# A change to a kernel

A Trainium2 kernel in Tile. Each change is traced through the code before it is run; then its result is given, and at the end why.

## The inputs

From the reference program:

~~~python
D_MODEL = 1024
BATCH = 1
SEQ = 2048
DEPTH = 1
CHUNK = 64
MEM_LEN = 256
FOX_HEADS = 8
FOX_HEAD_DIM = 64
FOX_WIDTH = FOX_HEADS * FOX_HEAD_DIM
POOL_WIDTH = D_MODEL - FOX_WIDTH
POOL_WINDOWS = (2, 4, 8, 16)
POOL_GROUPS = len(POOL_WINDOWS)
POOL_GROUP_DIM = POOL_WIDTH // POOL_GROUPS
IN_COLS = 3 * FOX_WIDTH + POOL_WIDTH + FOX_HEADS
MEM_HEADS = 4
MEM_HEAD_DIM = 128
MEM_WIDTH = MEM_HEADS * MEM_HEAD_DIM
D_FF = ((-(-8 * D_MODEL // 3) + 255) // 256) * 256
Q_BLOCK = 128
EPS = 1e-6
kernel_name = "fox_pool_hybrid_encoder"
_drawn_inputs = setup_inputs
def setup_inputs(seed: int = 0) -> dict:
    key = jax.random.key(seed)
    ks = jax.random.split(key, 24)
    f32 = jnp.float32
    D = D_MODEL
    def nrm(k, shape, fan_in):
        return jax.random.normal(k, shape, f32) * (fan_in ** -0.5)
    def gain(k, shape):
        return 1.0 + 0.05 * jax.random.normal(k, shape, f32)
    return {
        "x": jax.random.normal(ks[0], (BATCH, SEQ, D), f32),
        "mem": jax.random.normal(ks[1], (BATCH, MEM_LEN, D), f32),
        "g_mix": gain(ks[2], (DEPTH, D)),
        "w_in": nrm(ks[3], (DEPTH, D, IN_COLS), D),
        "b_forget": 3.0 + 0.5 * jax.random.normal(ks[4], (DEPTH, FOX_HEADS), f32),
        "g_q_fox": gain(ks[5], (DEPTH, FOX_HEAD_DIM)),
        "g_k_fox": gain(ks[6], (DEPTH, FOX_HEAD_DIM)),
        "w_pool": nrm(ks[7], (DEPTH, POOL_GROUPS, POOL_GROUP_DIM, POOL_GROUP_DIM), POOL_GROUP_DIM),
        "pool_scale": gain(ks[8], (DEPTH, POOL_WIDTH)),
        "w_out": nrm(ks[9], (DEPTH, D, D), D),
        "g_mem_q": gain(ks[10], (DEPTH, D)),
        "g_mem_kv": gain(ks[11], (DEPTH, D)),
        "w_mem_q": nrm(ks[12], (DEPTH, D, MEM_WIDTH), D),
        "w_mem_kv": nrm(ks[13], (DEPTH, D, 2 * MEM_WIDTH), D),
        "g_q_mem": gain(ks[14], (DEPTH, MEM_HEAD_DIM)),
        "g_k_mem": gain(ks[15], (DEPTH, MEM_HEAD_DIM)),
        "w_mem_out": nrm(ks[16], (DEPTH, MEM_WIDTH, D), MEM_WIDTH),
        "g_ffn": gain(ks[17], (DEPTH, D)),
        "w_gate_up": nrm(ks[18], (DEPTH, D, 2 * D_FF), D),
        "w_down": nrm(ks[19], (DEPTH, D_FF, D), D_FF),
    }
def setup_inputs(seed=0):
    import zlib
    import numpy as np
    out = dict(_drawn_inputs(seed))
    spreads = {}
    factors = {'g_q_fox': 6.075,
     'g_k_fox': 5.966,
     'g_mem_q': 8.0,
     'g_mem_kv': 8.0,
     'g_q_mem': 8.0,
     'g_k_mem': 8.0,
     'g_ffn': 8.0}
    for name, (base, spread) in spreads.items():
        noise = np.random.default_rng([zlib.crc32(name.encode()), seed]).standard_normal(out[name].shape)
        drawn = base * np.exp(spread * noise) if base else spread * noise
        out[name] = __import__('jax').numpy.asarray(drawn.astype(out[name].dtype))
    for name, factor in factors.items():
        out[name] = (out[name] * factor).astype(out[name].dtype)
    return out
~~~

## The kernel

This version passes the check below. Parts that the changes do not touch are left out, as marked.

~~~python
from contextlib import ExitStack
import concourse.bass as bass
import concourse.tile as tile
from concourse import mybir
from concourse.masks import make_identity
from concourse._compat import with_exitstack
F32 = mybir.dt.float32
F32R = mybir.dt.float32r
AF = mybir.ActivationFunctionType
ALU = mybir.AluOpType
AX = mybir.AxisListType
PSUM = bass.MemoryType.PSUM
DRAM = bass.MemoryType.DRAM
P = 128
S = 2048
D = 1024
KD = D // P
NT = S // P
H = 8
DH = 64
FOXW = H * DH
POOLW = D - FOXW
NG = 4
MEM = 256
MH = 4
MW = MH * P
# ... lines 27 to 30 left out
QKVF = 3 * FOXW + H
ZB = QKVF // 4
@with_exitstack
def block_kernel(ctx: ExitStack, tc: tile.TileContext, x, xT, memT, cols, rows, w_qkvf, w_p, w_pool, w_out,
                 w_mem_q, w_mem_kv, w_mem_out, w_gu, w_down, g_ffn_row, out):
# ... lines 36 to 38 left out
    act, dve, pool, pe, sp = nc.scalar, nc.vector, nc.gpsimd, nc.tensor, nc.sync
    def opened(stack, name, bufs=1, **kw):
        return stack.enter_context(tc.tile_pool(name=name, bufs=bufs, reuse_waits="tile", **kw))
    def f(ap):
        return ap.bitcast(F32)
    def sub_hi(lo, src, hi, eng=None):
        (eng or dve).tensor_tensor(out=lo, in0=src, in1=f(hi), op=ALU.subtract)
    def mm3(ps, st, mv, first, last, goes_on=False):
        (sh, sl), (mh, ml) = st, mv
# ... lines 48 to 50 left out
    def rsqrt(outp, ms, inv_n=None):
        if inv_n is not None:
            pool.tensor_scalar(out=ms, in0=ms, scalar1=inv_n, scalar2=EPS, op0=ALU.mult, op1=ALU.add)
        else:
            pool.tensor_scalar(out=ms, in0=ms, scalar1=EPS, scalar2=None, op0=ALU.add)
        n = ms.shape[-1]
        pool.tensor_tensor(out=outp, in0=ms, in1=mhalf[:, :n], op=ALU.pow)
    cst = opened(ctx, "cst")
    dr = opened(ctx, "dr", space=DRAM)
# ... lines 60 to 62 left out
    sp.dma_start(rowt[:], rows.partition_broadcast(P))
    g_mix, g_mem_q, g_mem_kv = (colt[:, 8 * i:8 * i + 8] for i in range(3))
    pscale, gq_mem, gk_mem = colt[:, 24:28], colt[:, 28:29], colt[:, 29:30]
    gqf, gkf, bfor = rowt[:, 0:64], rowt[:, 64:128], rowt[:, 128:136]
    pinv = rowt[:, 136:200].rearrange("p (g t) -> p g t", g=NG)
# ... lines 68 to 73 left out
    gffn = cst.tile([P, KD], F32, name="gffn")
    sp.dma_start(gffn[:], g_ffn_row.rearrange("(k p) -> p k", p=P))
    mhalf = cst.tile([P, 16], F32, name="mhalf")
    pool.memset(mhalf[:], -0.5)
    gqs = cst.tile([P, 2, DH], F32, name="gqs")
    dve.tensor_scalar(out=gqs[:, 0, :], in0=gqf, scalar1=-(DH ** -0.5), scalar2=None, op0=ALU.mult)
    dve.tensor_copy(gqs[:, 1, :], gkf)
    gqm = cst.tile([P, 1], F32, name="gqm")
# ... lines 82 to 88 stand in the diff
    mkvd = dr.tile([4, P, 1024], F32, name="mkvd")
    catT = [dr.tile([FOXW, 512], F32, name=f"catT{n}") for n in range(4)]
    poolT = [dr.tile([POOLW, 512], F32, name=f"poolT{n}") for n in range(4)]
    osum = {f"t{n}": dr.tile([P, 4, 512], F32, name=f"wo_t{n}") for n in range(1, 5)}
    h1d = [dr.tile([P, D], F32, name=f"h1d{n}") for n in range(NT)]
    h2d = [dr.tile([P, D], F32, name=f"h2d{n}") for n in range(NT)]
    xTk = xT.rearrange("(k p) t -> p k t", p=P)
    B = 256
    hps = ExitStack()
    hpa = opened(hps, "hpa")
    def slab(n, pl=None, dt=F32):
        n = ("qs", "kh", "kl", "cb")[n]
        return (pl or hpa).tile([P, S], dt, tag=n, name=n, bufs=1)
    pd = [dr.tile([P, NG, 512], F32, name=f"pd{n}") for n in range(4)]
    rstdd = [dr.tile([P, 4], F32, name=f"rstdd{n}") for n in range(4)]
    xstack, lstack = ExitStack(), ExitStack()
    zp = opened(lstack, "zp")
    jp = opened(lstack, "jp")
    xp = opened(xstack, "xp", side="right")
    class Slots:
        def __init__(self, pl, shape, name, n):
            self.pl, self.shape, self.name = pl, shape, name
            self.free = list(range(n))
        def take(self, dt):
            n = self.free.pop(0)
# ... lines 114 to 125 stand in the diff
        while len(xlow) > 4:
            xsl.free.append(xlow.pop(0))
        tiles = []
        for q in qs:
            n, raw = xsl.take(F32)
            sp.dma_start(raw[:], src[:, 2 * q:2 * q + 2, b * B:(b + 1) * B])
            tiles.append((n, raw))
        return tiles
    def x_split(tiles, part=None, qs=range(4)):
        for q in qs:
# ... lines 136 to 138 left out
            if part is not None:
                sq = part.v if q == 0 else zp.tile([P, 4, P], F32, tag="st", name="sq", bufs=4)[:].rearrange("p a c -> p (a c)")
# ... lines 141 to 143 left out
            m, lo = xsl.take(F32R)
            sub_hi(lo[:], raw[:], hi[:])
            xsl.free.append(n)
            xlow.append(m)
            tiles[q] = hi, lo
    def x_part(tiles, k):
        return tuple(t_[:, k % 2] for t_ in tiles[k // 2])
    def x_parts(tiles):
        return tuple(zip(*(x_part(tiles, k) for k in range(KD))))
    def split_gain(hi, lo, raw, gain):
        act.activation(hi, raw, AF.Copy, scale=gain)
        dve.scalar_tensor_tensor(out=lo, in0=raw, scalar=gain, in1=f(hi), op0=ALU.mult, op1=ALU.subtract)
    def split(hi, lo, raw, gain=None, eng=None):
        if gain is None:
            act.copy(hi, raw)
            sub_hi(lo, raw, hi, eng)
        else:
            split_gain(hi, lo, raw, gain)
    tt = lambda o, a_, b_, op, e_=dve: e_.tensor_tensor(out=o, in0=a_, in1=b_, op=op)
    cdr = cd[:].rearrange("(h i) t -> h (i t)", h=H)
    def load_values(h):
# ... lines 165 to 181 stand in the diff
        was = ExitStack()
# ... lines 183 to 191 stand in the diff
        THIRDS = [slice(n * QKVF // 3, (n + 1) * QKVF // 3) for n in range(3)]
        def load_w_in(k):
            if k < KD - 1:
                w_raw[k] = wsl.take(F32)
                sp.dma_start(w_raw[k][1][:], w_qkvf[k * P:(k + 1) * P, :])
            else:
# ... lines 198 to 200 left out
        def split_w_in(k):
            whi[k] = wa.tile([P, QKVF], F32R, tag=f"wh{k}", name=f"wh{k}", bufs=1)
            wlo[k] = wsl.take(F32R)[1]
            if k < KD - 1:
                split(whi[k][:], wlo[k][:], w_raw[k][1][:], g_mix[:, k:k + 1])
                wsl.free.append(w_raw[k][0])
            else:
                for s, cs in zip(w_raw[k], THIRDS):
                    split(whi[k][:, cs], wlo[k][:, cs], s.t[:, :cs.stop - cs.start], g_mix[:, k:k + 1])
                    s.free()
# ... lines 211 to 213 left out
        def split_w_p(k):
            split(wph[k], wpl[k], wp_raw[k].v, g_mix[:, k:k + 1])
            wp_raw[k].free()
        def project_p(hs, ls, zs, ks, gs=range(NG)):
            per = NG // len(zs)
            for k, g in ([(k, g) for k in ks for g in range(NG)] if per == 1 else
                         [(k, g) for g in gs for k in ks]):
                mm3(zs[g // per][:, g % per], (wph[k][:, g * P:(g + 1) * P], wpl[k][:, g * P:(g + 1) * P]),
                    (hs[k], ls[k]), k == 0, k == KD - 1)
        msx2 = small([P, NT, 2], "msx2")
        msx = small([P, NT], "msx")
        rows_in = {}
        def load_rows(i):
            rows_in[i] = [Slot() for _ in range(2)]
            for a, s in enumerate(rows_in[i]):
                sp.dma_start(s.v, x[i * P:(i + 1) * P, a * TB:(a + 1) * TB])
        def square_rows(i):
            for a, s in enumerate(rows_in.pop(i)):
                act.activation(s.v, s.v, AF.Square, scale=1.0 / 32.0, accum_out=msx2[:, i, a:a + 1])
                s.free()
        def row_stats(T):
            qs_ = slice(4 * T, 4 * T + 4)
            tt(msx[:, qs_], msx2[:, qs_, 0], msx2[:, qs_, 1], ALU.add, pool)
            rsqrt(rstd[:, qs_], msx[:, qs_])
            sp.dma_start(rstdd[T][:], rstd[:, qs_])
        NB = S // B
        places = [slab(n, dt=F32R) for n in range(4)]
        for k in range(KD):
            wph[k], wpl[k] = (places[2 * c + k // 4][:, k % 4 * 512:(k % 4 + 1) * 512] for c in range(2))
        def keep_p(b, zs, i):
            st = stage("pst")
            st2 = st[:].rearrange("p a c -> p (a c)").rearrange("p (a c) -> p a c", a=2)
            if len(zs) == NG:
# ... lines 247 to 252 left out
        for q in range(4):
            xt += x_load(0, qs=(q,))
# ... lines 255 to 257 left out
        zs = [zpp.tile([P, 2, B], F32, tag="z", name="zp", bufs=4) for _ in range(NG)]
        for k in range(KD):
            if k % 2 == 0:
                x_split(xt, qs=(k // 2,))
# ... lines 262 to 265 left out
        stores = [keep_p(0, zs, i) for i in range(2)]
        xt = nxt_raw
        for b in range(1, NB):
            hs, ls = x_parts(xt)
            nxt_raw = x_load((b + 1) % NB)
            load_w_in(b)
            for s_ in stores:
                s_()
            zs = [zpp.tile([P, 2, B], F32, tag="z", name="zp", bufs=4) for _ in range(2)]
            if b >= 2:
                load_rows(b - 2)
            project_p(hs, ls, zs, range(KD), (0, 1))
            split_w_in(b - 1)
            x_split(nxt_raw)
            stores = [keep_p(b, zs, 0)]
            project_p(hs, ls, zs, range(KD), (2, 3))
            if b >= 2:
                square_rows(b - 2)
            stores.append(keep_p(b, zs, 1))
            xt = nxt_raw
        split_w_in(NB - 1)
        row_stats(0)
        for s_ in stores:
            s_()
        def project(i, j, hs, ls, ns):
            zps = {n: zpp.tile([P, ZB], F32, tag="z", name="zps", bufs=4) for n in ns}
            ts = slice(j * P, (j + 1) * P)
            for n in ns:
                sl = slice(n * ZB, (n + 1) * ZB)
                for k in range(KD):
                    mm3(zps[n][:], (hs[k][:, ts], ls[k][:, ts]), (whi[k][:, sl], wlo[k][:, sl]), k == 0, k == KD - 1)
            return zps
        def scaled(i, zps):
            z = slab(i % 2)
            for n in zps:
                act.activation(z[:, n * ZB:(n + 1) * ZB], zps[n][:], AF.Copy, scale=rstd[:, i:i + 1])
            return z
        def normed_heads(i, z):
            vq = slab(3)
            vr = vq[:, :1024].bitcast(F32R).rearrange("p (h a d) -> p h a d", h=H, a=2)
            zv = z[:, 1024:1536].rearrange("p (h d) -> p h d", h=H)
            act.copy(vr[:, :, 0, :], zv)
            sub_hi(vr[:, :, 1, :], zv, vr[:, :, 0, :])
            sp.dma_start(vd[:, :, i, :].rearrange("h p c -> p h c"), vq[:, :1024].rearrange("p (h c) -> p h c", h=H))
            dve.tensor_tensor(out=fl[:, :, i], in0=z[:, 1536:1544], in1=bfor, op=ALU.add)
            qn = vq[:, 1024:]
            qf = qn.rearrange("p (h d) -> p h d", d=DH)
            act.activation(qn, z[:, :1024], AF.Square, scale=0.125)
            ms = small([P, 2 * H], "zms", 2)
            dve.tensor_reduce(out=ms[:], in_=qf, axis=AX.X, op=ALU.add)
            rq = small([P, 2 * H], "zrq", 2)
            rsqrt(rq[:], ms[:])
            return z, qn, rq
        def split_heads(z, qn, rq):
            qf = qn.rearrange("p (h d) -> p h d", d=DH)
            qa = qn.rearrange("p (a h d) -> p a h d", a=2, h=H)
            dve.tensor_tensor(out=qf, in0=z[:, :1024].rearrange("p (h d) -> p h d", d=DH),
                              in1=rq[:].unsqueeze(2).to_broadcast([P, 2 * H, DH]), op=ALU.mult)
            dve.tensor_tensor(out=qa, in0=qa, in1=gqs[:].unsqueeze(2).to_broadcast([P, 2, H, DH]),
                               op=ALU.mult)
            zr = slab(2, dt=F32R)[:].rearrange("p (h a d) -> p h a d", h=2 * H, a=2)
            act.copy(zr[:, :, 0, :], qf)
            sub_hi(zr[:, :, 1, :], qf, zr[:, :, 0, :])
            return zr
        def to_heads(i, zr, qs):
            for q in qs:
                st = stage("st")
                tp = tpp.tile([P, 4, P], F32, tag="tp", name="tp", bufs=3)
                for e in range(4):
# ... lines 335 to 341 stand in the diff
            sp.dma_start(raw.v.rearrange("p (g c) -> p g c", g=NG), w_pool.rearrange("g c d -> c g d"))
            wpool.extend(Slot(F32R) for _ in range(2))
            split(wpool[0].v, wpool[1].v, raw.v)
            raw.free()
        def window_load(g, T):
            if g == 0:
                rbs[T] = Slot()
                sp.dma_start(rbs[T].v, rstdd[T].rearrange("t q -> (t q)").partition_broadcast(P))
            s = Slot()
            sp.dma_start(s.t[:, HIS:], pd[T][:, g])
            return s
        quad = lambda v: v.rearrange("p (k c) -> p k c", k=4)
        def window(g, T, s):
            pT = s.t
            tt(quad(pT[:, HIS:]), quad(pT[:, HIS:]), rbs[T].v.rearrange("p (t q) -> p q t", q=4), ALU.mult)
            if g == NG - 1:
                rbs.pop(T).free()
            if T == 0:
                dve.memset(pT[:, :HIS], 0.0)
            else:
                dve.tensor_copy(pT[:, :HIS], tails[g][:])
            if T < NTB - 1:
                dve.tensor_copy(tails[g][:], pT[:, TB:])
            cur = s
            for st in range(g + 1):
                sh = 1 << st
                lead = 2 * sh - 1
                nx = Slot()
                tt(nx.t[:, lead:], cur.t[:, lead:], cur.t[:, lead - sh:HIS + TB - sh], ALU.add)
                if cur is not s:
                    cur.free()
                cur = nx
            if T == 0:
                fix = small([P, HIS], "fix")
                tt(fix[:], cur.t[:, HIS:2 * HIS], pinv[:, g], ALU.mult)
                tt(fix[:], fix[:], pT[:, HIS:2 * HIS], ALU.subtract)
            mixed = pT[:, HIS:]
            dve.scalar_tensor_tensor(out=mixed, in0=cur.t[:, HIS:], scalar=1.0 / (2 << g), in1=mixed,
                                     op0=ALU.mult, op1=ALU.subtract)
            if T == 0:
                dve.tensor_copy(pT[:, HIS:2 * HIS], fix[:])
            cur.free()
            mh, ml = Slot(F32R), Slot(F32R)
            split(mh.v, ml.v, mixed)
            s.free()
            return mh, ml
        def pooled(g, T, mx):
            ps = one_bank()
            gs = slice(g * P, (g + 1) * P)
            mm3(ps[:], (wpool[0].v[:, gs], wpool[1].v[:, gs]), tuple(m.v for m in mx), True, True)
            for m in mx:
                m.free()
            po = Slot()
            def rest():
                act.activation(po.v, ps[:], AF.Copy, scale=pscale[:, g:g + 1])
                pool.dma_start(poolT[T][g * P:(g + 1) * P, :], po.v)
                po.free()
            return rest
        def out_sums_load(n):
            k, cs = n // 2, slice(n % 2 * B, (n % 2 + 1) * B)
            r = [Slot() for _ in range(3)]
            for c in range(2):
                r0 = c * FOXW + k * P
                sp.dma_start(r[c].v.rearrange("p (a c) -> p a c", a=2),
                             w_out[r0:r0 + P, :].rearrange("p (a c) -> p a c", a=2)[:, :, cs])
            return r
        def out_sums(n, r):
            k, cs = n // 2, slice(n % 2 * B, (n % 2 + 1) * B)
            b11, b12 = r[0].v[:, :B], r[0].v[:, B:]
            b21, b22 = r[1].v[:, :B], r[1].v[:, B:]
            t3 = r[2].v[:, :B]
            tt(t3, b22, b12, ALU.subtract)
            tt(b12, b12, b11, ALU.subtract)
            tt(b22, b22, b12, ALU.subtract)
            tt(b21, b21, b22, ALU.subtract)
            for nm, v in (("t3", t3), ("t1", b12), ("t2", b22), ("t4", b21)):
                pool.dma_start(osum[nm][:, k, cs], v)
            for s in r:
                s.free()
        def cumulated():
            HN = H * NT
            sa, sb = Slot(), Slot()
            cp = [sa.t[:, n * HN:(n + 1) * HN] for n in range(4)] + [sb.t[:, :HN]]
            utri, e, mn = cp[:3]
            tots, car = (t_.rearrange("p (h i) -> p h i", h=H) for t_ in cp[3:])
            pool.affine_select(out=utri, in_=ones[:], pattern=[[1, P]], compare_op=ALU.is_ge, fill=0.0, base=0,
                               channel_multiplier=-1)
            pool.memset(cp[4], 0.0)
            yield
            flv = fl[:].rearrange("p h i -> p (h i)")
            dve.tensor_scalar(out=mn, in0=flv, scalar1=0.0, scalar2=None, op0=ALU.min)
            dve.scalar_tensor_tensor(out=e, in0=mn, scalar=2.0, in1=flv, op0=ALU.mult, op1=ALU.subtract)
            act.activation(e, e, AF.Exp)
            act.activation(e, e, AF.Ln, bias=ones[:, 0:1], scale=1.0)
            yield
            dve.tensor_tensor(out=e, in0=mn, in1=e, op=ALU.subtract)
            yield
            tot = one_bank()
            pe.matmul(tot[:, :HN], lhsT=ones[:], rhs=e, start=True, stop=True)
            dve.tensor_copy(cp[3], tot[:, :HN])
            for i in range(1, NT):
                pool.tensor_tensor(out=car[:, :, i:i + 1], in0=car[:, :, i - 1:i], in1=tots[:, :, i - 1:i], op=ALU.add)
            yield
            loc = one_bank()
            pe.matmul(loc[:, :HN], lhsT=utri, rhs=e, start=True, stop=True)
            dve.tensor_tensor(out=e, in0=loc[:, :HN], in1=cp[4], op=ALU.add)
            yield
            ctp = one_bank()
            pe.transpose(ctp[:, :P], e, ident[:])
            dve.tensor_copy(mn, ctp[:, :P])
# ... lines 452 to 476 stand in the diff
                if k == 0:
                    kvb[a, m] = zpp.tile([P, MW], F32, tag="z", name=f"kv{m}{a}", bufs=4)
# ... lines 479 to 489 stand in the diff
            for j in range(2):
# ... lines 491 to 543 stand in the diff
            for c in range(2):
                pe.matmul(ssp[:, m:m + 1], lhsT=mpart.v[:, c * B + m * P:c * B + (m + 1) * P], rhs=ones[:, 0:1], start=c == 0,
# ... lines 546 to 573 stand in the diff
        mks, msk = ([Slot() for _ in range(2)] for _ in range(2))
        heads_of = lambda v: v.rearrange("p (h d) -> p h d", h=MH)
        for m in range(2):
            act.activation(mks[m].v, kvb[0, m][:], AF.Copy, scale=mr[:, m:m + 1])
# ... lines 578 to 584 stand in the diff
        for m in range(2):
            ms = small([P, MH], "mkms", 2)
            dve.tensor_reduce(out=ms[:], in_=heads_of(msk[m].v), axis=AX.X, op=ALU.add)
            rk.append(small([P, MH], "mkr", 2))
            rsqrt(rk[m][:], ms[:], 1.0 / P)
        split_kv(12)
        kv(10)
        split_kv(13)
        kv(11)
        for m in range(2):
            tt(heads_of(mks[m].v), heads_of(mks[m].v), rk[m][:].unsqueeze(2).to_broadcast([P, MH, P]), ALU.mult)
        split_kv(14)
        kv(12)
        split_kv(15)
        kv(13)
        mkv = [kvp.tile([P, 1024], F32R, name=f"mkv{n}") for n in range(4)]
        mkh, mkl = (t_[:].rearrange("p (h m) -> p h m", h=MH) for t_ in mkv[:2])
        mvh, mvl = (t_[:].rearrange("p (m c) -> p m c", m=2) for t_ in mkv[2:])
        for m in range(2):
# ... lines 604 to 606 left out
            ms_ = slice(m * P, (m + 1) * P)
            split_gain(mkh[:, :, ms_], mkl[:, :, ms_], tp[:], gk_mem)
        for n in range(14, 16):
            kv(n)
        for n in range(2):
            pool.dma_start(mkvd[n], f(mkv[n][:]))
        for m in range(2):
# ... lines 614 to 627 stand in the diff
        sp.dma_start(raw, src[i // 4][:, i % 4 * P:(i % 4 + 1) * P].rearrange("(k p) t -> p k t", p=P))
    def load_first_pair():
        v = hp.tile([P, NT, P], F32R, tag="v", name="v", bufs=2)
        raw = [f(v[:, 4 * n:4 * n + 4]) for n in range(2)]
        lo = hp.tile([P, 4, P], F32R, tag="cm", name="x12l", bufs=3)
        hi = hp.tile([P, 4, P], F32R, tag="cm", name="x12h", bufs=3)
# ... lines 634 to 636 left out
        first_pair["x12"] = hi[:], lo[:]
        return raw
    def split_first_pair(raw):
        first_pair["raw"] = [r.rearrange("p k t -> p (k t)") for r in raw]
        for r, nm in zip(raw, ("x11", "x12")):
            hi, lo = first_pair[nm]
            act.copy(hi, r)
# ... lines 644 to 651 stand in the diff
        aps = opened(c0, "aps", space=PSUM)
        due = []
        def later(n, fn):
            due.append([n, fn])
        def tick():
            for e_ in due:
# ... lines 658 to 661 left out
        def score_items(unit):
            h, b = unit["u"]
            qs, kh, kl, cb, v = unit["head"]
            unit["l"] = l = tpool.tile([P, 4, 2], F32, tag="l", name="l", bufs=4)
            pool.memset(l[:], 0.0)
            unit["rows"] = []
            for q in range(4):
# ... lines 669 to 671 left out
                unit["rows"].append(s)
                cm = hp.tile([P, 512], F32, tag="cm", name="cm", bufs=3)
                w_ = (q + 1) * P
                pool.affine_select(out=cm[:, :w_], in_=cb[:, 512 * b:512 * b + w_], pattern=[[-1, w_]],
                                   compare_op=ALU.is_ge, fill=BIG, base=q * P, channel_multiplier=1)
                mx = tpool.tile([P, 5], F32, tag="mx", name="mx", bufs=8)
                for c in range(b + 1):
                    w = min(512, n - 512 * c)
                    wn = max(256, w)
                    cs = slice(512 * c, 512 * c + w)
                    ps = sps.tile([P, 512], F32, tag="s", name="sps", bufs=3)
                    for a, kk in enumerate((kh, kl)):
                        pe.matmul(ps[:, :wn], lhsT=qs[:, i * P:(i + 1) * P], rhs=kk[:, 512 * c:512 * c + wn],
                                  start=(a == 0), stop=(a == 1))
                    dve.tensor_tensor_reduce(out=s[:, cs], in0=ps[:, :w], in1=(cm[:, :w] if c == b else cb[:, cs]),
                                             scale=1.0, scalar=BIG, op0=ALU.add, op1=ALU.min, accum_out=mx[:, c:c + 1])
                    if c == b:
                        ng = mx[:, 4:5] if b else mx[:, 0:1]
                        if b:
                            later(3, lambda mx=mx, ng=ng: dve.tensor_reduce(out=ng, in_=mx[:, :b + 1], axis=AX.X,
                                                                             op=ALU.min))
                        def expo(s=s, l=l, q=q, ng=ng, n=n, g=0):
                            w2 = min(1024, n - 1024 * g)
                            sl = slice(1024 * g, 1024 * g + w2)
# ... lines 696 to 701 left out
        def inverse(unit):
            h, b = unit["u"]
            l = unit["l"]
            li = tpool.tile([P, 4], F32, tag="li", name="li", bufs=8)
# ... lines 706 to 709 left out
        def inverse_back(unit):
            h, b = unit["u"]
            unit["lb"] = lbs = tpool.tile([DH, 512], F32, tag="lbs", name="lbs", bufs=3)
            sp.dma_start(lbs[:], ld[4 * h + b].rearrange("t q -> (t q)").partition_broadcast(DH))
# ... lines 714 to 725 left out
        def value_items(unit):
# ... lines 727 to 732 left out
            def weighted(j, qa, ph, pl):
                for pm in (ph, pl):
# ... lines 735 to 743 left out
            for j in range(nk):
# ... lines 745 to 749 left out
                ph = tpool.tile([P, 512], F32R, tag="ph", name="ph", bufs=5)
                pl = tpool.tile([P, 512], F32R, tag="pl", name="pl", bufs=5)
                if qa < q0:
                    for t_ in (ph, pl):
                        pool.memset(f(t_[:, qa * P:q0 * P]), 0.0)
                sl = slice(q0 * P, 512)
                nchunk[0] += 1
                lag = LAG
                if nchunk[0] % SHARE == 0 and 0 < j < nk - 4:
                    lag += 2
                    pf = tpool.tile([P, 512], F32, tag="pf", name="pf", bufs=2)
                    act.copy(pf[:], tp[:])
                    pool.tensor_tensor(out=ph[:], in0=pf[:], in1=ones[:, 0:1].to_broadcast([P, 512]), op=ALU.mult)
                    sub_hi(pl[:], pf[:], ph[:], pool)
                else:
                    act.copy(ph[:, sl], tp[:, sl])
                    sub_hi(pl[:, sl], tp[:, sl], ph[:, sl])
                wait.append([lag, (j, qa, ph, pl)])
# ... lines 768 to 773 left out
        heads = {0: (*head0, v0)}
        units = [dict(u=(h, b)) for h in range(H) for b in range(NT // 4)]
        def halves(pl):
            t_ = [slab(n, pl, F32R) for n in range(4)]
            return [(t_[n // 4][:, n % 4 * 512:(n % 4 + 1) * 512], t_[2 + n // 4][:, n % 4 * 512:(n % 4 + 1) * 512])
                        for n in range(8)]
        def load_out_quarters():
            parts = halves(hpa)
            for n, (hi, lo) in enumerate(parts):
                ob[("b11", "b21")[n // 4], n % 4] = hi, lo
                def load(n=n, hi=hi, lo=lo):
                    raw = spool.tile([P, 512], F32, tag="s0", name="wor", bufs=4)
                    sp.dma_start(raw[:], w_out[n * P:(n + 1) * P, :512])
                    later(14, lambda: split(hi, lo, raw[:], eng=pool))
                later(4 + 4 * n, load)
        def load_out_sums():
            parts = halves(hpb)
            for c in range(4):
                nm = ("t2", "t1")[c // 2]
                raw = spool.tile([P, 1024], F32, tag="s1", name="wos", bufs=4)
                sp.dma_start(raw[:].rearrange("p (k c) -> p k c", k=2), osum[nm][:, 2 * (c % 2):2 * (c % 2) + 2])
                for n in range(2 * c, 2 * c + 2):
                    ob[nm, n % 4] = hi, lo = parts[n]
                    later(11 + 3 * n, lambda hi=hi, lo=lo, v=raw[:, n % 2 * 512:(n % 2 + 1) * 512]: split(hi, lo, v))
# ... lines 798 to 804 stand in the diff
                elif h + 1 == H and b == 3:
                    load_out_quarters()
                un["head"] = heads[h]
                yield from score_items(un)
            raw = load_first_pair()
            later(9, lambda: split_first_pair(raw))
# ... lines 811 to 814 left out
        with in_order(EN.DVE, EN.Activation, EN.SP):
            sg, vg = all_scores(), all_values()
            lead, more = 0, True
            while True:
                if more and lead < LEAD:
                    n = next(sg, None)
                    more = n is not None
                    lead += more
                else:
                    n = next(vg, None)
                    if n is None:
# ... lines 826 to 830 left out
    def turn(bank, src, n, hi, lo, gain=None):
        for q in range(0, n, 4):
# ... lines 833 to 835 left out
            if gain is None:
                act.copy(hi(q), tp[:])
                sub_hi(lo(q), tp[:], hi(q))
            else:
                act.activation(hi(q), tp[:], AF.Copy, scale=gain)
                dve.scalar_tensor_tensor(out=lo(q), in0=tp[:], scalar=gain, in1=f(hi(q)), op0=ALU.mult,
                                         op1=ALU.subtract)
    FT = 512
    hTd = [dr.tile([KD, P, FT], F32, name=f"hTd{n}") for n in range(S // FT)]
    actd = [[dr.tile([P, FT], F32, name=f"act{t}b{n}") for n in range(S // FT)] for t in range(NF)]
    SLABS = ("s2", "s1", "x11", "x12")
    NK = NF // 2
    wsum = [{f"t{n}": dr.tile([P, FT], F32, name=f"wt{n}k{k}") for n in range(1, 5)} for k in range(NK)]
    act_sum = [[{f"s{n}": dr.tile([P, FT], F32, name=f"as{n}k{k}p{p_}") for n in range(1, 5)} for k in range(NK)]
               for p_ in range(2)]
    late_d = {op: [dr.tile([P, FT], F32, name=f"{op}d{j}") for j in range(4)] for op in ("s3", "s4")}
    ops = {}
    def slab_op(op):
        n = SLABS.index(op)
        hi, lo = (slab(2 * (n % 2) + c, (hpa, hpb)[n // 2], F32R) for c in range(2))
        ops[op] = [(hi[:, j * FT:(j + 1) * FT], lo[:, j * FT:(j + 1) * FT]) for j in range(4)]
    def token_ops(ps_, j, raw, names, eng=dve):
# ... lines 858 to 861 left out
        def put(nm, v):
            if nm in names:
                split(*ops[nm][j], v)
            elif nm in late_d:
# ... lines 866 to 895 left out
        raw = pl.tile([P, KD, 2, P], F32, tag=tag, name="graw", bufs=2 if tag == "v" else 1)
# ... lines 897 to 944 left out
    def tile_place(i, pl):
        h1s[i] = (f(pair_place(7)[:]).rearrange("p a c -> p (a c)") if i % 6 == 2 else
                  pl.tile([P, D], F32, tag=f"h1{i % 6}", name="h1", bufs=1)[:])
# ... lines 948 to 958 left out
    def transposed(src, n, hi, lo, gain=None, bank=tp_bank):
# ... lines 960 to 1131 left out
    with mstack, ExitStack() as c0:
# ... lines 1133 to 1141 left out
        def weights_tm(pm, pTh, pTl, j):
            ts = slice(j * P, (j + 1) * P)
# ... lines 1144 to 1158 left out
        def mem_out(i, h1, mo, a):
            ts = slice((i % 2) * P, (i % 2 + 1) * P)
            as_ = slice(a * 512, (a + 1) * 512)
# ... lines 1162 to 1188 left out
        with in_order(EN.SP):
            pts, mod, wm = {}, {}, {}
# ... lines 1191 to 1193 left out
            for n in range(2, NT + 1):
# ... lines 1195 to 1215 left out
                if 0 <= i < NT:
                    if i % 2 == 0:
                        pts[i // 2] = [ptp.tile([P, MH, 2, B], F32R, tag=t, name=t, bufs=1) for t in ("pTh", "pTl")]
# ... lines 1219 to 1235 left out
                        wm[h, a] = hi, lo = [w4.tile([P, 512], F32R, name=f"wm{h}{a}{c}") for c in "hl"]
# ... lines 1237 to 1250 left out
            head = weight_ops(head_raw)
# ... lines 1252 to 1254 left out
    with hps, ExitStack() as c0:
# ... lines 1256 to 1316 left out
        def gate_up(ps_, between, follow, head, turned=0):
# ... lines 1318 to 1372 left out
        def down(ps_, between):
# ... lines 1374 to 1377 left out
            as_ = lambda nm: lambda k: act_sum[ps_][k][nm][:]
# ... lines 1379 to 1384 left out
            for n, (xs, wsrc, banks, begins, to) in enumerate(products):
# ... lines 1386 to 1399 left out
                def take(j, fresh):
                    o = outs[to][j]
                    dve.tensor_tensor(out=o, in0=ps[j], in1=o, op=ALU.add)
                    if not fresh or to == "21":
                        rows_, cs = place(j)
                        pool.dma_start(out[rows_, cs], o)
# ... lines 1406 to 1487 left out
def kernel(**inputs):
# ... lines 1489 to 1492 left out
    for name, a in _laid_out(inputs).items():
        arrays[f"in_{name}_dram"] = a
        args.append(nc.dram_tensor(f"in_{name}_dram", a.shape, mybir.dt.from_np(a.dtype), kind="ExternalInput").ap())
    args.append(nc.dram_tensor("out_0_dram", (S, D), F32, kind="ExternalOutput").ap())
# ... lines 1497 to 1500 left out
~~~

## The check

Each version is built for the chip and then run in the instruction-level simulator with its race detector on. The run must end, and the outputs must be finite and agree with the reference within bounds. A version can fail by a data race, a semaphore race, a deadlock, NaN or inf, wrong values, a read of memory that it has not written, or a refusal by the build. The simulator fills memory that was never written with NaN and refuses most reads of bytes that still belong to an earlier tile. Tile gives a tile its slot at its first write; tiles of one tag take their slots in the order in which the code first writes them, while other ready work may be reordered; a deadlock over slots is found when the kernel is built.

## Change 1, to the kernel above

~~~diff
--- before.py
+++ after.py
@@ -82,7 +82,7 @@
     dve.tensor_scalar(out=gqm[:], in0=gq_mem, scalar1=P ** -0.5, scalar2=None, op0=ALU.mult)
     rstd = cst.tile([P, NT], F32, name="rstd")
     fl = cst.tile([P, H, NT], F32, name="fl")
-    qkT = [dr.tile([4, P, S], F32, name=f"qkT{n}") for n in range(2 * H // 4)]
+    qkT = [[dr.tile([4, P, 512], F32, name=f"qkT{n}t{t}") for t in range(4)] for n in range(2 * H // 4)]
     vd = dr.tile([H, P, NT, P], F32, name="vd")
     cd = dr.tile([P, P], F32, name="cd")
     ld = [dr.tile([P, 4], F32, name=f"ld{n}") for n in range(4 * H)]
@@ -114,12 +114,14 @@
             return n, self.pl.tile(self.shape, dt, tag=f"{self.name}{n}", name=f"{self.name}{n}", bufs=1)
     HIS, TB, NTB = 16, 512, 4
     jsl = Slots(jp, [P, TB + HIS], "jl", 14)
+    jobs_in = [jsl]
     class Slot:
         def __init__(self, dt=F32):
-            self.n, self.t = jsl.take(dt)
+            self.of = jobs_in[0]
+            self.n, self.t = self.of.take(dt)
             self.v = self.t[:, :TB]
         def free(self):
-            jsl.free.append(self.n)
+            self.of.free.append(self.n)
     xsl = Slots(xp, [P, 2, B], "xl", 9)
     xlow = []
     def x_load(b, src=xTk, qs=range(4)):
@@ -165,17 +167,23 @@
         v = hp.tile([P, NT, P], F32R, tag="v", name="v", bufs=2)
         sp.dma_start(f(v[:]), vd[h])
         return v
-    def load_head(h, pl, queue=sp):
+    def load_head_part(h, head, n):
+        qs, kh, kl, cb = head
+        m, ts = h % 4, slice(512 * n, 512 * (n + 1))
+        sp.dma_start(f(qs[:, ts]), qkT[h // 4][n][m])
+        for a in range(2):
+            as_ = slice(a * DH, (a + 1) * DH)
+            sp.dma_start(f(kh[as_, ts]), qkT[2 + h // 4][n][m, :DH])
+            sp.dma_start(f(kl[as_, ts]), qkT[2 + h // 4][n][m, DH:])
+    def load_gates(h, cb):
+        sp.dma_start(cb[:], cdr[h].partition_broadcast(P))
+    def load_head(h, pl, parts=range(4)):
         qs, kh, kl = (slab(n, pl, F32R) for n in range(3))
         cb = slab(3, pl)
-        for lo, hi in ((0, 512), (512, 1536), (1536, S)) if h == 0 else ((0, S),):
-            ts = slice(lo, hi)
-            queue.dma_start(f(qs[:, ts]), qkT[h // 4][h % 4, :, ts])
-            for a in range(2):
-                as_ = slice(a * DH, (a + 1) * DH)
-                queue.dma_start(f(kh[as_, ts]), qkT[2 + h // 4][h % 4, :DH, ts])
-                queue.dma_start(f(kl[as_, ts]), qkT[2 + h // 4][h % 4, DH:, ts])
-            queue.dma_start(cb[:, ts], cdr[h, ts].partition_broadcast(P))
+        for n in parts:
+            load_head_part(h, (qs, kh, kl, cb), n)
+        if len(parts) == 4:
+            load_gates(h, cb)
         return qs, kh, kl, cb
     head0 = []
     with xstack, in_order(EN.DVE, EN.Activation, EN.Pool, EN.SP):
@@ -183,9 +191,10 @@
         wa = opened(was, "wa", side="right")
         tpp = opened(xstack, "tpp", space=PSUM)
         zpp = opened(xstack, "zpp", space=PSUM)
-        small = lambda shape, tag, bufs=1: zp.tile(shape, F32, tag=tag, name=tag, bufs=bufs)
+        here = [zp]
+        small = lambda shape, tag, bufs=1: here[0].tile(shape, F32, tag=tag, name=tag, bufs=bufs)
         one_bank = lambda: tpp.tile([P, 512], F32, tag="ss", name="ss", bufs=1)
-        stage = lambda name: zp.tile([P, 4, P], F32, tag="st", name=name, bufs=4)
+        stage = lambda name: here[0].tile([P, 4, P], F32, tag="st", name=name, bufs=4 if here[0] is zp else 3)
         whi, wlo, w_raw = [None] * KD, [None] * KD, [None] * KD
         wph, wpl, wp_raw = [None] * KD, [None] * KD, [None] * KD
         wsl = Slots(wa, [P, QKVF], "wl", KD)
@@ -335,7 +344,7 @@
                     pe.transpose(tp[:, e, :].bitcast(F32R),
                                  zr[:, 4 * q + e].rearrange("p a d -> p (a d)"), identr[:])
                 act.copy(st[:], tp[:])
-                sp.dma_start(qkT[q][:, :, i * P:(i + 1) * P].rearrange("h p t -> p h t"), st[:])
+                sp.dma_start(qkT[q][i // 4][:, :, i % 4 * P:(i % 4 + 1) * P].rearrange("h p t -> p h t"), st[:])
         wpool, rbs, tails = [], {}, [small([P, HIS], f"tail{g}") for g in range(NG)]
         def pool_weights():
             raw = Slot()
@@ -452,25 +461,24 @@
             sp.dma_start(cd[:], mn)
             yield
         kvraw, kvw, kvb = {}, {}, {}
-        EARLY = 3
+        EARLY = 8
         def load_kv(n):
             a, k = divmod(n, KD)
             s = Slot() if n < EARLY else None
-            kvraw[n] = v = s.v if s else kvp.tile([P, MW], F32, tag="kr", name="kr", bufs=8)[:]
-            kvraw[n, "s"] = s
-            sp.dma_start(v, w_mem_kv[k * P:(k + 1) * P, a * MW:(a + 1) * MW])
+            kvraw[n] = s, s.v if s else kvp.tile([P, MW], F32, tag="kr", name="kr", bufs=8)[:]
+            sp.dma_start(kvraw[n][1], w_mem_kv[k * P:(k + 1) * P, a * MW:(a + 1) * MW])
         def split_kv(n):
             k = n % KD
-            if n < EARLY:
+            s, raw = kvraw.pop(n)
+            if n < 2:
                 hl = [Slot(F32R) for _ in range(2)]
-                kvw[n] = tuple(s.v for s in hl)
-                kvraw[n, "hl"] = hl
+                kvw[n] = tuple(h_.v for h_ in hl)
             else:
                 t_ = kvp.tile([P, 2, MW], F32R, tag="kw", name="kw", bufs=8)
                 kvw[n] = t_[:, 0], t_[:, 1]
-            split(*kvw[n], kvraw[n], g_mem_kv[:, k:k + 1])
-            if n < EARLY:
-                kvraw[n, "s"].free()
+            split(*kvw[n], raw, g_mem_kv[:, k:k + 1])
+            if s:
+                s.free()
         def kv(n):
             a, k = divmod(n, KD)
             for m in range(2):
@@ -479,11 +487,11 @@
                 mh, ml = x_part(xt, k)
                 ms_ = slice(m * P, (m + 1) * P)
                 mm3(kvb[a, m][:], (mh[:, ms_], ml[:, ms_]), kvw[n], k == 0, k == KD - 1)
-            for s in kvraw.pop((n, "hl"), ()):
-                s.free()
         xt = nxt_raw
-        zr, st_, mx, po, jobs = None, None, None, None, {}
+        zr, st_, mxs, jobs = None, None, [], {}
         pool_weights()
+        sums_at = (0, 1, 2, 3, 4, 9, 10, 11)
+        averages = lambda i: [i] if i < 6 else [2 * i - 6, 2 * i - 5] if i < 8 else [i + 2] if i < 14 else []
         pts = {0: window_load(0, 0)}
         for b in range(NB):
             hs, ls = x_parts(xt)
@@ -491,53 +499,59 @@
                 i = 2 * b + j
                 if j == 0:
                     xt = x_load(b + 1) if b + 1 < NB else x_load(0, memT.rearrange("(k p) m -> p k m", p=P))
-                if i + 1 < NT:
-                    pts[i + 1] = window_load((i + 1) % NG, (i + 1) // NG)
+                for w in averages(i + 1):
+                    pts[w] = window_load(w % NG, w // NG)
                 if i < 10:
                     load_rows(i + 6)
                 if i >= 12:
-                    for n in {12: (0,), 13: (1,), 14: (2,)}.get(i, ()):
+                    for n in {14: range(3), 15: range(3, EARLY)}.get(i, ()):
                         load_kv(n)
-                elif i % 3 != 2:
-                    jobs["sums"] = out_sums_load(i - i // 3 - 0)
+                elif i in sums_at:
+                    jobs["sums"] = out_sums_load(sums_at.index(i))
                 zps = project(i, j, hs, ls, range(1))
                 if i > 1:
                     to_heads(i - 2, zr, (3,))
-                if mx is not None:
-                    po = pooled((i - 1) % NG, (i - 1) // NG, mx)
-                zps.update(project(i, j, hs, ls, range(1, 4)))
-                mx = window(i % NG, i // NG, pts.pop(i))
-                if po is not None:
+                pos = []
+                for n in range(1, 4):
+                    if mxs:
+                        for po in pos:
+                            po()
+                        w, m = mxs.pop(0)
+                        pos = [pooled(w % NG, w // NG, m)]
+                    zps.update(project(i, j, hs, ls, range(n, n + 1)))
+                mxs = [(w, window(w % NG, w // NG, pts.pop(w))) for w in averages(i)]
+                for po in pos:
                     po()
                 if i < 10:
                     square_rows(i + 6)
-                if i >= 13:
-                    split_kv(i - 13)
                 if i > 0:
                     zr = split_heads(*st_)
+                if i == NT - 1:
+                    split_kv(0)
+                    split_kv(1)
                 if "sums" in jobs:
-                    out_sums(i - i // 3, jobs.pop("sums"))
+                    out_sums(sums_at.index(i), jobs.pop("sums"))
                 if i in (1, 5, 9):
                     row_stats((i + 6) // 4)
                 if i == NT - 1:
                     was.close()
                     kvp = opened(xstack, "kvp", side="right")
-                    for n in range(EARLY, EARLY + 8):
-                        load_kv(n)
                 z = scaled(i, zps)
                 if i > 0:
-                    to_heads(i - 1, zr, range(3))
-                st_ = normed_heads(i, z)
+                    to_heads(i - 1, zr, range(3 if i < NT - 1 else 4))
+                if i < NT - 1:
+                    st_ = normed_heads(i, z)
                 if j == 0:
                     if b + 1 < NB:
                         x_split(xt)
                     else:
                         mpart = Slot()
                         x_split(xt, mpart)
-        cum = cumulated()
-        next(cum)
+        here[0] = kvp
+        jobs_in[0] = Slots(kvp, [P, TB + HIS], "kl", 6)
         kv(0)
-        to_heads(NT - 2, zr, (3,))
+        split_kv(2)
+        split_kv(3)
         kv(1)
         ssp = one_bank()
         for m in range(2):
@@ -546,28 +560,31 @@
                           stop=c == 1)
         mms, mr = small([P, 2], "mms"), small([P, 2], "mr")
         dve.tensor_copy(mms[:], ssp[:, :2])
+        rsqrt(mr[:], mms[:])
+        st_ = normed_heads(NT - 1, z)
+        for n in range(4, EARLY):
+            split_kv(n)
+        lstack.close()
+        hpb = opened(hps, "hpb")
+        hpa, hpb = hpb, hpa
+        for n in range(EARLY, 2 * KD):
+            load_kv(n)
+        head0.extend(load_head(0, hpa, range(3)))
+        cum = cumulated()
+        next(cum)
+        next(cum)
         kv(2)
-        po = pooled(NG - 1, NTB - 1, mx)
-        po()
-        rsqrt(mr[:], mms[:])
-        for n in range(3, 6):
-            split_kv(n)
+        kv(3)
+        split_kv(8)
         next(cum)
-        kv(3)
-        split_kv(6)
+        kv(4)
         zr = split_heads(*st_)
-        for n in range(EARLY + 8, 2 * KD):
-            load_kv(n)
-        kv(4)
         next(cum)
-        split_kv(7)
         kv(5)
-        next(cum)
-        split_kv(8)
+        split_kv(9)
         kv(6)
-        split_kv(9)
+        split_kv(10)
         kv(7)
-        split_kv(10)
         to_heads(NT - 1, zr, range(4))
         next(cum)
         kv(8)
@@ -578,7 +595,8 @@
         for m in range(2):
             act.activation(msk[m].v, mks[m].v, AF.Square)
         next(cum)
-        head0.extend(load_head(0, hpa))
+        load_gates(0, head0[3])
+        load_head_part(0, head0, 3)
         split_kv(11)
         kv(9)
         rk = []
@@ -614,14 +632,12 @@
             split_gain(mvh[:, m], mvl[:, m], kvb[1, m][:], mr[:, m:m + 1])
         for n in range(2, 4):
             pool.dma_start(mkvd[n], f(mkv[n][:]))
-        lstack.close()
         hp = opened(hps, "hp")
         v0 = load_values(0)
     LEAD, LAG = 22, 3
     EX, X2, INV = 7, 2, 2
     BACK, SCALE = 22, 12
     SHARE = 8
-    hpb = opened(hps, "hpb")
     ob, first_pair = {}, {}
     pair_tiles = lambda p_: (8 * (p_ // 4) + p_ % 4, 8 * (p_ // 4) + p_ % 4 + 4)
     def load_part(raw, src, i):
@@ -644,8 +660,8 @@
             sub_hi(lo, r, hi)
             first_pair[nm] = tuple(t_.rearrange("p k t -> p (k t)") for t_ in (hi, lo))
     with ExitStack() as c0:
+        tpool = opened(c0, "tpool")
         spool = opened(c0, "spool")
-        tpool = opened(c0, "tpool")
         tpool.tile([P, 96], F32, name="pad")
         sps = opened(c0, "sps", space=PSUM)
         tps = opened(c0, "tps", space=PSUM)
@@ -798,7 +814,7 @@
         def all_scores():
             for un in units:
                 h, b = un["u"]
-                if b == 1 and h + 1 < H:
+                if b == (1 if h else 2) and h + 1 < H:
                     heads[h + 1] = load_head(h + 1, (hpa, hpb)[(h + 1) % 2])
                 if b == 3 and h + 1 < H:
                     heads[h + 1] += (load_values(h + 1),)
~~~

### Trace

1. Hunks in order.
- `qkT` becomes 4 x 4 DRAM tiles [4, P, 512].
- `Slot` takes from `jobs_in[0]` and frees to `self.of`.
- `load_head` is split into `load_head_part` and `load_gates`.
- `small` and `stage` allocate from `here[0]`; tag "st" has 3 buffers in `kvp`.
- The `to_heads` store uses `qkT[q][i // 4]`.
- `EARLY = 8`; only n < 2 split into Slots, and those are never freed.
- Main loop: new `sums_at`, `averages`, list `mxs`, and a different last trip.
- Tail: Slots "kl" (6) in `kvp`, `lstack.close()` moved up, `hpb` opened early and swapped with `hpa`, head 0 loaded in parts.
- `tpool` and `spool` swap their opening order; head 1 loads at b == 2.

2. Windows. `averages` gives 0..5 for i = 0..5, [6,7] at 6, [8,9] at 7, 10..15 at i = 8..13, nothing at 14, 15. All 16 appear once, ascending, so `tails[g]` goes T by T. `pooled(15)` runs at i = 14, which replaces the removed tail call. Loads occur one trip earlier: w=4 at i=3, w=8 at i=6, w=12 at i=9. Is `rstdd[T]` written by then? `row_stats((i + 6) // 4)` gives T=1 at i=1, T=2 at i=5, T=3 at i=9. At i=9 the order inside the trip matters: `for w in averages(i + 1): pts[w] = window_load(w % NG, w // NG)` stands at the top of the trip. `averages(10)` = [12], so `window_load(0, 3)` runs there. With g == 0 it issues `sp.dma_start(rbs[T].v, rstdd[T]...)` reading `rstdd[3]`.

3. The writer of `rstdd[3]` is `sp.dma_start(rstdd[T][:], rstd[:, qs_])` in `row_stats`. The calls are `row_stats(0)` before the loop and `if i in (1, 5, 9): row_stats((i + 6) // 4)`, near the end of the trip. For i=9 this is (15)//4 = 3. It also needs `square_rows(15)`, run at i=9 through `square_rows(i + 6)`, after the projections. So the read of `rstdd[3]` is traced before its only printed write, in the same trip. In the old code window 12 was loaded at the top of i=11, two trips after the write.

4. Recheck of the smaller T. w=4: `averages(4)` = [4], loaded at the top of i=3, after the write at i=1. w=8: `averages(7)` = [2*7-6, 2*7-5] = [8, 9], loaded at the top of i=6, after the write at i=5. Recheck for i=10: 10 < 6 and 10 < 8 are false, 10 < 14 gives [12]. Only T=3 is out of order.

5. What follows from it? Tile tracks dependencies by access history in trace order. The load at the top of i=9 has no earlier writer, so it waits on nothing about `rstdd[3]`. The later store becomes a write after read and is held behind the load. Both are SP DMAs under `in_order(... EN.SP)`. The load thus reads a DRAM tile nobody has written, on every schedule. If the read is refused, the run ends there as a read of unwritten memory. If it returns the NaN fill, `tt(quad(pT[:, HIS:]), ..., rbs[T].v..., ALU.mult)` at i=10 spreads NaN into windows 12..15, `poolT[3]` and `out`. Tile gives a tile its slot at its first write, and the read comes before that; how the builder treats this for a DRAM tile is not in the printed lines.

6. Does something fail earlier, at trace time? `Slots.take` pops from a list of 14 and fails when empty. Held throughout: 2 `wpool`. Trip i=6, the top: `rbs[1]` 1, `pts` 6 and 7 is 2, `mxs` for w=5 is 2, total 7. Loads of w=8 (`rbs[2]` plus s) and w=9 add 3: 10. `load_rows(12)` adds 2: 12; 6 is not in `sums_at`. `pooled(5)` frees 2 and takes `po`: 11. `window(2, 1)` peaks at +2 in the sums (13), then frees `cur` and takes mh, ml (13), frees s: 12. `window(3, 1)` frees `rbs[1]`: 11, sums +2: 13, mh, ml 13, end 12. After `po()` and `square_rows`: 9.
Trip i=7: load w=10: 10, rows: 12. `pooled(6)`: 11, `po()` 10, `pooled(7)`: 9. Two windows: w=8 peaks 11, ends 10; w=9 peaks 12, ends 11. End: 8.
Trip i=9, the top: `wpool` 2, `rbs[2]`, `pts[11]`, mx of w=10 is 2: 6. Loads +2: 8, rows 10, sums +3: 13. `pooled`: 12. `window(3, 2)` frees `rbs[2]`: 11, peak 13. The list never empties here.

7. Trips 14 and 15. At 14: `wpool` 2, mx of w=15 is 2, kv raw 3: 7, then 5 (`mpart` makes 6). At 15: five more raw: 11. `split_kv(0)` takes 2 (13) and frees 1; `split_kv(1)` takes 2 (14) and frees 1. The peak is exactly 14, which fits.

8. `one_bank` has one buffer. With two entries in `mxs`, `for po in pos: po()` evacuates the first bank before the next `pooled`, and the last `po()` follows the windows. Each "ss" tile is read before the next is written.

9. `lstack.close()` moved up. Users of `jp` after it? `kv(0)`, `kv(1)` (the Slot halves), `mpart` in the `ssp` matmuls and `split_kv(4..7)` all precede the close. `cumulated()` takes `sa`, `sb` from "kl", and `mks`, `msk` take 4 more: 6 of 6. `mms`, `mr`, `rq` come from `kvp` through `here[0]`. Tag "kw", 8 buffers: splits 2..7 then 8, 9 fill it, and `split_kv(10)` follows `kv(2)`. "kr" holds 8..15, exactly 8.

10. The swap. `slab` reads the enclosing `hpa`. `st_ = normed_heads(NT - 1, z)` runs before the swap, so z and `vq` sit in the old pool. `split_heads` after the swap calls `slab(2, dt=F32R)` on the new `hpa`, tag "kl", one buffer, already given to head 0's `kl` and written by `load_head(0, hpa, range(3))`. That `kl` is last read in attention, which needs `load_head_part(0, head0, 3)`, which needs `to_heads(NT - 1, zr, ...)`, which needs this `zr`. If `hpa, hpb = hpb, hpa` stands in the scope `slab` closes over, as its indentation under `with xstack` shows, `zr` waits for a slot that frees only after its own consumer. That is a slot cycle, and such a cycle is found when the kernel is built.

11. Test of step 10. `n = ("qs", "kh", "kl", "cb")[n]` makes slab 2 tag "kl"; `(pl or hpa).tile(..., bufs=1)`. `load_head(0, hpa, ...)` is called after the swap, so it passes the new pool. `split_heads` passes no `pl`, and `hpa` is a variable of `block_kernel`, rebound by the swap. Both tiles share pool and tag. Write order: head 0's `kl` first, `zr` second. The release of `kl` depends on all its accessors, among them `sp.dma_start(f(kl[as_, ts]), qkT[2 + h // 4][n][m, DH:])` for n = 3, which reads `qkT[2][3]`, written from `st`, from `tp`, from `zr`. No printed line breaks this chain.

12. Remaining places. The `qkT` store at i=15 goes to tile 3, columns 384:512; parts 0..2 need tiles i <= 11, done in the loop. `cb` is loaded after the `cd` store. Space totals cannot be formed.

13. Weighing. Two certain faults: the early read of `rstdd[3]` (steps 2 to 5), met during the run, and the "kl" slot cycle (steps 10, 11), met at build. The build precedes the run, so the deadlock should be reported first, unless the builder stops on the unwritten DRAM tile before scheduling reaches the tail. The forecast is a deadlock.

Verdict before the run: it deadlocks (chance of passing: 3 in 100).

### Result

The version deadlocked.

~~~text
DeadlockException: Deadlock detected!
Tile kl_4710 (needed by I-4711, InstTensorCopy from kernel.py::336) is waiting for a slot of tag 'kl' (without tag= or offset=, a tile's tag is its name) of pool 'hpb' (bufs=1); all of that tag's slots are held by kl_4661.
If the tiles on a line above must be live at the same time, raise bufs= for their tag or give some of them another tag.
  line 1513, in kernel: with tile.TileContext(nc) as tc:
~~~

## Trying a fix

Steps 10 and 11 found it: `kl_4710` is `zr` of the tail `split_heads`, `kl_4661` head 0's `kl`, both in `hpb`, bufs=1. The tail call needs the old pool. Steps 2 to 5's early `rstdd[3]` read is mended too: `window` loads `rbs[T]`.

~~~diff
--- before.py
+++ after.py
@@ -326,5 +326,5 @@
             rsqrt(rq[:], ms[:])
             return z, qn, rq
-        def split_heads(z, qn, rq):
+        def split_heads(z, qn, rq, pl=None):
             qf = qn.rearrange("p (h d) -> p h d", d=DH)
             qa = qn.rearrange("p (a h d) -> p a h d", a=2, h=H)
@@ -333,5 +333,5 @@
             dve.tensor_tensor(out=qa, in0=qa, in1=gqs[:].unsqueeze(2).to_broadcast([P, 2, H, DH]),
                                op=ALU.mult)
-            zr = slab(2, dt=F32R)[:].rearrange("p (h a d) -> p h a d", h=2 * H, a=2)
+            zr = slab(2, pl, F32R)[:].rearrange("p (h a d) -> p h a d", h=2 * H, a=2)
             act.copy(zr[:, :, 0, :], qf)
             sub_hi(zr[:, :, 1, :], qf, zr[:, :, 0, :])
@@ -354,7 +354,4 @@
             raw.free()
         def window_load(g, T):
-            if g == 0:
-                rbs[T] = Slot()
-                sp.dma_start(rbs[T].v, rstdd[T].rearrange("t q -> (t q)").partition_broadcast(P))
             s = Slot()
             sp.dma_start(s.t[:, HIS:], pd[T][:, g])
@@ -363,4 +360,7 @@
         def window(g, T, s):
             pT = s.t
+            if g == 0:
+                rbs[T] = Slot()
+                sp.dma_start(rbs[T].v, rstdd[T].rearrange("t q -> (t q)").partition_broadcast(P))
             tt(quad(pT[:, HIS:]), quad(pT[:, HIS:]), rbs[T].v.rearrange("p (t q) -> p q t", q=4), ALU.mult)
             if g == NG - 1:
@@ -579,5 +579,5 @@
         next(cum)
         kv(4)
-        zr = split_heads(*st_)
+        zr = split_heads(*st_, hpb)
         next(cum)
         kv(5)
~~~

After the swap `hpb` is the old pool. Its "kl" slot last held the `zr` of tile 14, whose readers stand earlier, and head 1 claims it only during attention, so the cycle is gone. Window 12 now reads `rstdd[3]` at i=10, after the store at i=9. A `rbs` Slot is taken later and never adds to the 14. The remaining risk is the space total of the left-out pools, or a fault the deadlock hid. Chance of passing: 77 in 100.

The patched version passed the check.

The run confirms that the patched version builds and passes the check; it was not run on a chip. The patch cures the slot cycle. The move of the `rbs[T]` load mends the early read by the code, but no run tested it alone. It gives up loading the scales of each T a trip ahead. Finishing the row statistics a trip earlier would keep that, if the Slots allow it.

## Why change 1 failed

A tag with `bufs=1` has one slot, taken at the first write and held until the tile's last access; the check's text gives the first write, and the message shows the slot still held by the first tile. Before the change `load_head(0, hpa)` came after the last `to_heads`, when `zr` was finished. The second fault has its own rule: a read is ordered only behind writes that stand before it in the code. Before the change window 12 was loaded two trips after `row_stats(3)`.

On a chip. The build stops while the instructions are being ordered, so no program exists and nothing reaches a chip.

The trace in hindsight. Steps 10 and 11 decided it. The count in step 7 holds: `pooled` frees the two slots of window 15, `po = Slot()` takes one and `po.free()` returns it, so 7 falls to 5, and `mpart` gives 6; the peak of 14 stands. Step 5 left open how the builder treats the early read of `rstdd[3]`; the message shows that the deadlock was reported instead. No run met that second fault, and the patched version does not have it: `window(0, 3)` issues the read at i = 10, after the write at i = 9. Step 10 rested on the printed indentation of the swap, which the result confirms.

To carry over. When a change rebinds a pool name that a helper uses as its default, list every later call of the helper and check which pool and tag it now lands in. With `bufs=1`, a tile written second must not feed any access of the tile written first. When a change moves loads earlier, check that the write of each loaded tile still stands before the load.
